# A change to a kernel

A Trainium2 kernel in Tile. Each change is traced through the code before it is run; then its result is given, and at the end why.

## The inputs

From the reference program:

~~~python
D_MODEL = 1024
BATCH = 1
SEQ = 512
DEPTH = 1
GRID_W = 64
N_MEM = 256
HEAD_DIM = 64
MIX_WIDTH = D_MODEL
POOL_WIDTH = MIX_WIDTH // 4
POOL_WINDOWS = (2, 4, 8, 16)
POOL_GROUP = POOL_WIDTH // len(POOL_WINDOWS)
MLSTM_WIDTH = MIX_WIDTH // 4
MLSTM_HEADS = MLSTM_WIDTH // HEAD_DIM
MLSTM_CHUNK = 128
MLSTM_CONV = 5
ATTN_Q_WIDTH = MIX_WIDTH // 2
ATTN_Q_HEADS = ATTN_Q_WIDTH // HEAD_DIM
ATTN_KV_HEADS = ATTN_Q_HEADS // 4
ATTN_KV_WIDTH = ATTN_KV_HEADS * HEAD_DIM
Q_BLOCK = 128
ROPE_THETA = 10000.0
IN_SPLITS = (POOL_WIDTH, MLSTM_WIDTH, MLSTM_WIDTH, MLSTM_WIDTH, MLSTM_WIDTH,
             2 * MLSTM_HEADS, 2 * MLSTM_HEADS, ATTN_Q_WIDTH, ATTN_KV_WIDTH, ATTN_KV_WIDTH)
IN_COLS = sum(IN_SPLITS)
CA_HEADS = 4
CA_WIDTH = D_MODEL // 2
CA_HEAD_DIM = CA_WIDTH // CA_HEADS
N_EXPERTS = 16
EC_CAPACITY_FACTOR = 2
D_FF_EXPERT = 2 * D_MODEL
EPS = 1e-6
F32 = jnp.float32
CTX_LEN = 256
MLA_HEADS = 8
MLA_NOPE = 64
MLA_ROPE = 32
MLA_V = 64
Q_LORA = 256
KV_LORA = 128
def setup_inputs(seed=0):
    out = dict(first_inputs(seed))
    for name, value in second_inputs(seed + 1).items():
        if name != "x":
            out[name + "_2"] = value
    return out
def setup_inputs(seed=0):
    import zlib
    import numpy as np
    out = dict(_drawn_inputs(seed))
    spreads = {}
    factors = {'mlstm_norm_g': 3.433,
     'q_norm_g': 8.0,
     'k_norm_g': 8.0,
     'norm_mem_g': 5.406,
     'ctx_2': 5.752,
     'b_mod_2': 8.0,
     'norm_g_2': 8.0,
     'g_cq_2': 8.0,
     'w_uq_2': 5.453,
     'g_ckv_2': 8.0,
     'rpb_2': 55.545}
    for name, (base, spread) in spreads.items():
        noise = np.random.default_rng([zlib.crc32(name.encode()), seed]).standard_normal(out[name].shape)
        drawn = base * np.exp(spread * noise) if base else spread * noise
        out[name] = jnp.asarray(drawn.astype(out[name].dtype))
    for name, factor in factors.items():
        out[name] = (out[name] * factor).astype(out[name].dtype)
    return out
~~~

## The kernel

This version passes the check below. Parts that the changes do not touch are left out, as marked.

~~~python
import math
from contextlib import ExitStack
import concourse.bass as bass
import concourse.tile as tile
from concourse import mybir
from concourse._compat import with_exitstack
F32 = mybir.dt.float32
F32R = mybir.dt.float32r
BF = mybir.dt.bfloat16
I32 = mybir.dt.int32
AF = mybir.ActivationFunctionType
OP = mybir.AluOpType
# ... lines 13 to 32 left out
PXE=1
NW_=9
# ... lines 35 to 49 left out
P3W=2
P3H=6
P3L=2
EPS = 1e-6
ORDER = ("s0 O0 o0 O1 n0 o1 s1 o2 s2 t0 O2 n1 O3 t1 o3 n3 n2 t3 f3 q0 t2 c1 c0 q1 f1 f2 v0 c3 c2 W1 W0 v1 f0 "
         "w0 w1 a0 W2 a1 b0 w2 d0 b1 W3 d1 a2 w3 b2 a3 d2 b3 d3")
C_ID, C_TRG, C_TRI, C_ONE, C_SEL = 0, 128, 256, 384, 385
NSEL = 44
C_BM = C_SEL + NSEL
# ... lines 59 to 66 stand in the diff
@with_exitstack
def body(ctx, tc, a, stop=None, dump=None):
    nc = tc.nc
    V, S, G, T = nc.vector, nc.scalar, nc.gpsimd, nc.tensor
    dump = dump or (lambda name, ap: None)
    uid = [0]
    def nm(p):
        uid[0] += 1
        return f"{p}{uid[0]}"
    class Pool:
        def __init__(self, name, side, sizes):
            self.cm = ExitStack()
            self.p = self.cm.enter_context(tc.tile_pool(name=name, bufs=1, side=side, reuse_waits="tile"))
            ctx.enter_context(self.cm)
            self.sizes = sizes
        def __call__(self, tag, shape, dt=F32, name=None):
            return self.p.tile(list(shape), dt, name=nm(name or tag), tag=tag, bufs=self.sizes[tag])
        def close(self):
            self.cm.close()
    con = ctx.enter_context(tc.tile_pool(name="con", bufs=1, side="left"))
    sm = ctx.enter_context(tc.tile_pool(name="sm", bufs=3, side="left"))
    ptn = ctx.enter_context(tc.tile_pool(name="ptn", bufs=1, space=bass.MemoryType.PSUM, reuse_waits="tile"))
    PS = {}
    def psum(**tags):
# ... lines 91 to 94 left out
        PS["pool"] = cm.enter_context(
            tc.tile_pool(name=nm("psum"), bufs=1, space=bass.MemoryType.PSUM, reuse_waits="tile"))
        ctx.enter_context(cm)
        PS.update(tags)
    def ps(shape=(128, 512), dt=F32, tag="ps"):
        if tag == "tn":
            return ptn.tile(list(shape), dt, name=nm("ps"), tag=tag, bufs=2)
        return PS["pool"].tile(list(shape), dt, name=nm("ps"), tag=tag, bufs=PS[tag])
    def mm(out, l, r, st, sp):
        T.matmul(out, l, r, start=st, stop=sp)
    def mm3(out, L, R, st, sp):
        T.matmul(out, L[0], R[0], start=st, stop=False)
        T.matmul(out, L[0], R[1], start=False, stop=False)
        T.matmul(out, L[1], R[0], start=False, stop=sp)
    def evac_hl(hi, lo, p):
        S.activation(hi, p, AF.Copy)
        V.tensor_sub(lo, p, hi.bitcast(F32))
    def tsl(t):
        return slice(t * 128, (t + 1) * 128)
    def rsqrt(ss, n, w, name, keep=None):
        v = rs_tile(w, name, "v")
        V.tensor_scalar(v, ss, 1.0 / n, EPS, op0=OP.mult, op1=OP.add)
        return rsqrt_of(v, w, name, keep)
    def rs_tile(w, name, n):
        return sm.tile([128, w], F32, name=nm(name + n), tag=f"rs{n}{w}", bufs={6: 1, 8: 1, 16: 2}.get(w, 3))
# ... lines 120 to 126 left out
        for _ in range(3):
# ... lines 128 to 134 left out
    class HL:
# ... lines 136 to 139 left out
        def buf(self, i):
            if self.h[i] is None:
                self.h[i] = self.pool(self.tag, [128, self.per, self.n], F32R, self.name + "h")
                tag = self.last if self.last and i == len(self.l) - 1 else self.tag
                self.l[i] = self.pool(tag, [128, self.per, self.n], F32R, self.name + "l")
            return self.h[i], self.l[i]
# ... lines 146 to 149 left out
        def blk(self, i, j0, j1, s):
            h, l = self.buf(i)
            return h[:, j0:j1, s], l[:, j0:j1, s]
    class WStream:
        def __init__(self, pool, specs, pools, loads=3, raw="w4", part="h4"):
# ... lines 155 to 160 left out
        def load(self, upto):
            while self.nl < min(upto, len(self.specs)):
                src, k0, nk, c0, n, _ = self.specs[self.nl]
                cs = c0 if isinstance(c0, tuple) else ((c0, n),)
                w = self.pool(self.raw_t, [128, nk, sum(m for _, m in cs)], F32, "w")
                o = 0
                for c, m in cs:
                    nc.sync.dma_start(
                        w[:, :, o:o + m],
                        src[k0 * 128:(k0 + nk) * 128, c:c + m].rearrange("(k p) c -> p k c", p=128))
                    o += m
                self.raw[self.nl] = w
                self.nl += 1
# ... lines 174 to 190 left out
        def get(self, i):
            self.split(i + 1)
            return self.parts[i]
# ... lines 194 to 196 left out
        def ahead(self, upto):
            self.split(upto)
            self.load(upto + self.loads)
    def transpose_hl(src, dst, t, tag="tn"):
# ... lines 201 to 207 left out
    def sumsq(src, junk):
        ss = sm.tile([128, 1], F32, name=nm("ss"), tag="ss1")
        S.activation(junk, src, AF.Square, accum_out=ss)
        return ss
    def rms_tok(pool, src, grow, tag="b4"):
        o = pool(tag, [128, 1024], F32, "xn")
        r = rsqrt(sumsq(src, o), 1024, 1, "rn")
        V.scalar_tensor_tensor(o, src, r, grow, op0=OP.mult, op1=OP.mult)
# ... lines 216 to 226 left out
    class Filler:
# ... lines 228 to 230 left out
        def add(self, g):
# ... lines 232 to 241 left out
    def rows(dst, c0, n, eng=None):
        (eng or nc.gpsimd).dma_start(dst, a["rows"][0:1, c0:c0 + n].to_broadcast([128, n]))
# ... lines 244 to 248 left out
    cst = con.tile([128, NCST], F32, name="cst")
    cols = con.tile([128, NCOL], F32, name="cols")
    w_in = a["w_in"][0]
    nc.scalar.dma_start(cst[:, :C_ID + 128], a["cst"][:, :C_ID + 128])
    ident = cst[:, C_ID:C_ID + 128]
# ... lines 254 to 257 left out
    mrow = con.tile([128, R_NMEM - R_QG], F32, name="mrow")
    V.memset(csil[:, 0:1], 0.0)
    S.activation(csil[:, 0:1], csil[:, 0:1], AF.Tanh)
    psum(pp=4, mo=1, pl=1)
    mid = Pool("mid", "right", {"b8": 3, "r8": 1, "m8": 1})
# ... lines 263 to 271 left out
    specs = [(src, k0, 4, c, n, None) for src, c, n in blocks for k0 in (0, 4)]
# ... lines 273 to 301 left out
    def tok_block(w, n, act, nt=4, nk=8, ak0=0, tag="pp"):
        per = 2 if n <= 256 else 1
        for t in range(nt):
            if t % per == 0:
                p = ps(tag=tag)
            pv = p[:, (t % per) * n:(t % per) * n + n]
# ... lines 308 to 322 left out
                p = ps(tag="pp")
# ... lines 324 to 345 left out
    for n, (o, sc) in (("k", (R_KG - R_QG, 1.0)), ("q", (0, 0.125))):
# ... lines 347 to 353 left out
    def head_norm_rope(src, nh, tab, dst):
# ... lines 355 to 358 left out
        ss = sm.tile([128, 4 * nh], F32, name=nm("hss"), tag=f"hss{nh}", bufs=nh // 2)
# ... lines 360 to 406 left out
    gts = con.tile([128, 4, 16], F32, name="gts")
# ... lines 408 to 421 left out
            p = ps(tag="pp")
# ... lines 423 to 434 left out
        for t, _, p in tok_block(w, 264, hn):
# ... lines 436 to 451 left out
        V.tensor_tensor(t1, t1, f, op=OP.min)
        S.activation(t1, t1, AF.Exp)
        S.activation(t1, t1, AF.Ln, bias=1.0)
        V.scalar_tensor_tensor(lf, f, 0.0, t1, op0=OP.min, op1=OP.subtract)
# ... lines 456 to 499 left out
        S.activation(thr, thr, AF.Exp, scale=-1.0)
# ... lines 501 to 511 left out
            p = ps(tag="pp")
# ... lines 513 to 536 left out
    def side_sig():
        for m in range(4):
            sg = pi("b2", [128, 512], F32, "sg")
# ... lines 540 to 544 left out
        S.activation(og, og, AF.Tanh, scale=0.5)
        cc = cols[:, G_C:G_C + 16]
        S.activation(csil, cc, AF.Tanh, scale=0.5)
        V.scalar_tensor_tensor(csil, csil, 1.0, cc, op0=OP.add, op1=OP.mult)
# ... lines 549 to 559 left out
        for _ in g:
            pass
    pi.close()
    psum(sc=2, po=1, ms=2, pp=1)
# ... lines 564 to 568 left out
        p = ps((128, 256), tag="pp")
        for hf in range(2):
# ... lines 571 to 584 left out
    def attn():
# ... lines 586 to 598 left out
        def scores(u):
            t, pr = units[u]
            pp = [ps(tag="sc"), ps(tag="sc")]
# ... lines 602 to 619 left out
        def turn(u):
            out = []
            for hf in range(2):
                pp = ps((128, 4, 128), tag="tn")
# ... lines 624 to 632 left out
        def pv(u):
# ... lines 634 to 636 left out
            kv = pr // 2
# ... lines 638 to 657 left out
    def mlstm():
        hs = pB("hs", [128, 4, 4, 64], F32, "hs")
        A = {}
        def scores(h):
            hr = slice((h % 2) * 64, (h % 2) * 64 + 64)
            Ds = [pB("d2", [128, 640], F32, "D") for _ in range(4)]
            for d in range(2):
# ... lines 665 to 667 left out
                for s in range(4):
# ... lines 669 to 671 left out
                    else:
                        S.activation(Ds[s][:, nf:], z[:, :640 - nf], AF.Exp, scale=-1.0,
                                     bias=atok[:, s, 32 + h:33 + h])
            for s in range(4):
# ... lines 676 to 680 left out
                G.affine_select(D[:, 0:128], D[:, 0:128], pattern=[[1, 128]], compare_op=OP.is_ge, fill=0.0,
                                base=0, channel_multiplier=-1)
# ... lines 683 to 688 left out
        def values(h):
            hh = hs[:, :, h]
            t2 = pB("mt", [128, 4, 64], F32, "t2")
            for d in range(2):
                p = ps(tag="ms")
                order = range(4) if d == 0 else range(3, -1, -1)
# ... lines 695 to 703 left out
                p2 = ps(tag="ms")[:, :260].rearrange("p (t c) -> p t c", t=4)
# ... lines 705 to 714 left out
            ss = sm.tile([128, 4], F32, name=nm("mss"), tag="mss")
# ... lines 716 to 736 left out
    ga, gm, gd = attn(), mlstm(), modul()
# ... lines 738 to 743 left out
        for _ in g:
            pass
    if stop == "attn":
        for k in range(8):
            dump(f"yh{k}", yT(k)[0].bitcast(F32))
            dump(f"yl{k}", yT(k)[1].bitcast(F32))
        dump("mk", mk.rearrange("p a b -> p (a b)"))
        dump("mv", mv.rearrange("p a b -> p (a b)"))
        dump("thr", thr.rearrange("p a b -> p (a b)"))
        return
    pB.close()
    pa.close()
    psum(**P1P)
    NW, NW1, NT = NW_, 4, 12
    ring = [f"w{r}" for r in range(NW)]
    pools_e = {"x": Pool("pe1x", "right", {r: 1 for r in ring[1:NW1]})}
    def slot(r, shape, name):
        return pools_e["z" if r >= NW1 else "x"](ring[r], shape, F32, name)
# ... lines 762 to 773 stand in the diff
                w = mid(("r8", "m8")[j], [128, 2, 1024], F32, "we")
                nc.sync.dma_start(w, src[:, 2 * j:2 * j + 2])
# ... lines 776 to 788 stand in the diff
        def __call__(self, tag, shape, dt, name):
            if self.n % 4 == 0:
# ... lines 791 to 797 stand in the diff
    grow = pb("e4", [128, 1024], F32, "grow")
    rows(grow, R_NMEM, 1024)
    def out_rows(t, act, w0, cs):
        for c in cs:
            p = ps()
            for i in range(2):
                h, l = ws.get(w0 + 2 * c + i)
                for k in range(4):
                    mm3(p[:, 256 * i:256 * i + 256], act(k), (h[:, k], l[:, k]), k == 0, k == 3)
            xs = x[:, t, 512 * c:512 * c + 512]
            V.tensor_add(xs, xs, p)
    h2T = [HL(mid, "b8", 8, 8, 256, "h2T", r) for r in ("r8", None)]
# ... lines 810 to 812 left out
    def mem_turn(t):
        transpose_hl(nx.pop(t), h2T[t // 2], t % 2, TN[t])
# ... lines 815 to 827 left out
        m = sm.tile([128, 4], F32, name=nm("mm"), tag="mm4")
# ... lines 829 to 874 left out
        for j0 in (0, 4):
# ... lines 876 to 887 left out
        p = ps(tag="pp")
# ... lines 889 to 900 left out
        V.tensor_scalar(av, av, e, None, op0=OP.mult)
# ... lines 902 to 904 left out
    steps = dict(
        s=lambda i: ws.ahead(splits[i]), o=lambda t: out_rows(t, lambda k: yT(k, tsl(t)), W_O0, (0,)),
        O=lambda t: out_rows(t, lambda k: yT(k, tsl(t)), W_O0, (1,)), n=mem_norm,
        t=mem_turn, q=mem_q, c=mem_scores, v=mem_out, w=lambda t: mem_wo(t, (0,)), W=lambda t: mem_wo(t, (1,)), f=lambda i: wx.first(i, i + 1), a=router_turn, b=router_aff, d=router_norm)
    for v in ORDER.split():
        steps[v[0]](int(v[1]))
    if stop == "aff":
        dump("mrow", mrow)
        dump("x2", x.rearrange("p a b -> p (a b)"))
        for i in range(2):
            dump(f"xn3{i}", xn3[i].rearrange("p a b -> p (a b)"))
        dump("aff", aff.rearrange("p a b -> p (a b)"))
        return
    pb.close()
    pw.close()
    psum(gu=3, dn=1, sc=2)
    p2 = Pool("p2", "left", {"b2": PB2, "xe": PXE})
    pools_e["z"] = Pool("pe2", "right", {r: 1 for r in ring[NW1:]})
    for r in range(NW1, NW):
        slot(r, [128, 4, 1024], "first")
    for r in FO:
        wx.first(r, r + 1)
    p = ps(tag="tn")
    for j in range(2):
        T.transpose(p[:48, tsl(j)], aff[:, j], ident)
    work = [p2("b2", [48, 256], F32, "work") for _ in range(2)]
    V.tensor_copy(work[0], p[:48, :256])
    best = p2("b2", [48, 64], F32, "best")
    bidx = p2("b2", [48, 64], mybir.dt.uint32, "bidx")
    for r in range(8):
        c = slice(8 * r, 8 * r + 8)
        src, dst = work[r % 2], work[1 - r % 2]
        V.max(best[:, c], src)
        V.max_index(bidx[:, c], best[:, c], src)
        if r < 7:
            V.match_replace(dst, best[:, c], src, -1.0)
    both = p2("b2", [48, 2, 2, 64], F32, "both")
    G.memset(both, 0.0)
    for h in range(2):
        r = slice(32 * h, 32 * h + 16)
        twice = lambda v: v[r, None, ::1 - 2 * h].to_broadcast([16, 2, 64])
        V.tensor_copy(both[r, 0], twice(best))
        V.tensor_scalar(both[r, 1], twice(bidx), 256.0 * h, None, op0=OP.add)
    p = ps((128, 2, 64), tag="tn")
    for i in range(2):
        T.transpose(p[:, i, :48], both[:, i].rearrange("p a b -> p (a b)"), ident[:48, :48])
    gate = con.tile([128, 16], F32, name="gate")
    tokc = con.tile([128, 2, 8], F32, name="tokc")
    g2, t2 = (p2("b2", [128, 2, 16], F32, "halves") for _ in range(2))
    ge = sm.tile([128, 16], F32, name="ge", bufs=1)
    S.activation(t2, p[:, 1].rearrange("p (h e) -> p h e", e=32)[:, :, :16], AF.Copy)
    V.tensor_copy(g2, p[:, 0].rearrange("p (h e) -> p h e", e=32)[:, :, :16])
    V.tensor_tensor(ge, g2[:, 0], g2[:, 1], op=OP.is_ge)
    V.tensor_sub(t2[:, 0], t2[:, 0], t2[:, 1])
    V.tensor_mul(t2[:, 0], t2[:, 0], ge)
    td = [t2[:, h].rearrange("p (q e) -> p e q", e=2) for h in range(2)]
    V.tensor_add(tokc[0:64], td[0][0:64], td[1][0:64])
    V.tensor_add(tokc[64:128], td[0][64:128, ::-1], td[1][64:128, ::-1])
    V.tensor_max(gate, g2[:, 0], g2[:, 1])
    iota = p2("b2", [128, 512], F32, "iota")
    G.iota(iota, pattern=[[1, 512]], base=0, channel_multiplier=0, allow_small_or_imprecise_dtypes=True)
    XE, Y = {}, {}
    def pick(q, i):
        o = p2("b2", [128, 512], F32R, "ot")
        V.tensor_scalar(o, iota, tokc[:, i, q:q + 1], None, op0=OP.is_equal)
        return o
    def gather(q, n=4):
        o = pick(q, 0)
        p = ps((128, 4, 128), tag="tn")
        for t in range(4):
            T.transpose(p[:, t], o[:, tsl(t)].bitcast(F32), ident)
        ot = p2("b2", [128, 4, 128], F32, "otT")
        S.activation(ot, p, AF.Copy)
        xe = XE[q] = p2("xe", [128, 8, 128], F32, "xe")
        for g in range(8 // n):
            p = ps((128, n, 128), tag="tn")
            for j in range(n):
                k = n * g + j
                for t in range(4):
                    mm(p[:, j], xn3[t // 2][:, t % 2, k * 128:(k + 1) * 128], ot[:, t], t == 0, t == 3)
            gc = cols[:, G_FFN + n * g:G_FFN + n * g + n]
            if n == 1 and g % 2:
                S.activation(xe[:, g], p[:, 0], AF.Copy, scale=gc)
            else:
                V.tensor_mul(xe[:, n * g:n * g + n], p, gc[:, :, None].to_broadcast([128, n, 128]))
            yield
    def scatter(q):
        y = Y.pop(q)
        ot = [pick(q, i) for i in range(2)]
        for t in range(4):
            for d in range(2):
                p = ps(tag="sc")
                mm(p, ot[d][:, tsl(t)], y[:, 2 * d], True, False)
                mm(p, ot[d][:, tsl(t)], y[:, 2 * d + 1], False, True)
                xs = x[:, t, 512 * d:512 * d + 512]
                V.tensor_add(xs, xs, p)
            yield
    def run(g, n=99):
        for _ in range(n):
            if next(g, 0) == 0:
# ... lines 1005 to 1021 stand in the diff
        def act(pg, pu):
            h = p2("b2", [128, 512], F32, "hid")
            S.activation(h, pg, AF.Silu)
            V.tensor_mul(h, h, pu)
            return h
        def turn(h):
            p = ps((128, 4, 128), tag="tn")
            for j in range(4):
                T.transpose(p[:, j], h[:, tsl(j)], ident)
            hT = p2("b2", [128, 4, 128], F32, "hT")
            S.activation(hT, p, AF.Copy)
            return hT
# ... lines 1034 to 1047 stand in the diff
        mid_a(1)
        pg = up(2)
        h0 = turn(h0)
        h1 = act(pg, up(3))
        mid_b(0)
        p = ps(tag="dn")
        down(0, h0, p)
        h1 = turn(h1)
        mid_b(1)
        down(1, h1, p)
        if i == 0:
            Y[q] = mid("b8", [128, 4, 512], F32R, "y")
        for d in range(2):
            r = slice(64 * (d ^ i), 64 * (d ^ i) + 64)
            g = gate[r, e:e + 1]
            S.activation(Y[q][r, 2 * d], p[r], AF.Copy, scale=g)
            V.scalar_tensor_tensor(Y[q][r, 2 * d + 1], p[r], g, Y[q][r, 2 * d].bitcast(F32),
# ... lines 1065 to 1122 stand in the diff
    sc = iter(())
    ga = iter(())
    for e in range(NEX):
        q, i = divmod(e, 2)
        if i == 0:
            if q:
                sc = scatter(q - 1)
            expert(e, lambda n: run(sc, 1 + 3 * n), lambda n: None, lambda: run(first, 1))
        elif q < 7:
# ... lines 1132 to 1139 stand in the diff
    run(scatter(7))
    if stop == "x3":
        dump("x3", x.rearrange("p a b -> p (a b)"))
        return
# ... lines 1144 to 1150 stand in the diff
    specs += blk(160, 1)
    specs += [(a["w_uq_2"][0], 0, 2, 384 * i, 384, None) for i in range(2)]
    specs += [(w_ukv, 0, 1, 512, 512, None), (w_ukv, 0, 1, 0, 512, "u2")]
    X_KB, X_UQ, X_UV, X_UK = 4, 6, 8, 9
    X_G, X_O, X = {}, {}, {}
    def gate_specs(i, n):
        X_G[i, n] = len(specs)
        return blk((2976, 4000)[n] + 256 * i, 1)
    def add_specs(order):
        nonlocal specs
        for v in order.split():
            if v[0] == "G":
# ... lines 1163 to 1166 left out
            else:
                X[v] = len(specs)
                specs += blk(*{"K": (416, 1), "Q": (1952, 2), "V": (672, 2), "A": (1440, 2), "B": (2464, 2)}[v])
# ... lines 1170 to 1175 left out
        specs += [(a["w_ob_2"][0], 0, 4, 256 * i, 256, None)]
    X_OUT = len(specs)
    specs += [(a["w_out_2"][0], k, 4, 256 * i, 256, "b8" if i == 3 else None) for i in range(4) for k in (0, 4)]
    pools3 = {}
    w3 = WStream(p3, specs, pools3, loads=P3L)
    def gated(i, w):
        if i >= X_OUT:
            c = specs[i][3]
# ... lines 1184 to 1203 stand in the diff
        ss = sm.tile([128, 2, 2], F32, name=nm("fss"), tag="fss", bufs=2)
        for i in range(2):
            xt = x[:, 2 * q + i]
            S.activation(h[:, i], xt, AF.Square, accum_out=ss[:, 0, i:i + 1])
            V.tensor_mul(xt, xt, cx["g"][:, 1])
            S.activation(h[:, i], xt, AF.Square, accum_out=ss[:, 1, i:i + 1])
        v = rs_tile(4, "fn", "v")
        V.tensor_scalar(v[:, 0:2], ss[:, 0], 1.0 / 1024, EPS, op0=OP.mult, op1=OP.add)
        V.tensor_scalar(ss[:, 0], v[:, 0:2], EPS, None, op0=OP.mult)
        V.scalar_tensor_tensor(v[:, 2:4], ss[:, 1], 1.0 / 1024, ss[:, 0], op0=OP.mult, op1=OP.add)
# ... lines 1214 to 1222 stand in the diff
        h = hn2[t // 2][:, t % 2]
# ... lines 1224 to 1250 stand in the diff
    pools_e["x"].close()
    mid.close()
    p3m = Pool("p3m", "left", {"b8": 3, "b2": 4, "b3": 4})
    pm = pools3["u2"] = Pool("pm", "right", {"kr": 3, "kt": MKT, "P": MP, "PT": MPT, "b12": 1, "u2": 2, "qt": MQT, "q1": MQ1})
    rope2 = pm("q1", [128, 2, 4, 32], F32, "rope2")
    nc.gpsimd.dma_start(rope2, a["rope2"])
    tck = p3m("b8", [128, 6, 160], F32, "tck")
    tcq = p3m("b8", [128, 4, 256], F32, "tcq")
# ... lines 1259 to 1280 stand in the diff
        S.activation(junk, pp[t][:, 160:416], AF.Square, accum_out=ssq[:, t:t + 1])
        V.tensor_copy(tck[:, t], pp[t][:, :160])
        S.activation(tcq[:, t], pp[t][:, 160:416], AF.Copy)
    rq = rsqrt(ssq, 256, 4, "rcq")
    V.tensor_mul(tcq, tcq, rq[:, :, None].to_broadcast([128, 4, 256]))
    rk = rsqrt(ssk, 128, 6, "rck")
    V.tensor_mul(tck[:, :, :128], tck[:, :, :128], rk[:, :, None].to_broadcast([128, 6, 128]))
    def hl_gain(h, l, p, g):
        S.activation(h, p, AF.Copy, scale=g)
        V.scalar_tensor_tensor(l, p, g, h.bitcast(F32), op0=OP.mult, op1=OP.subtract)
    def rope_2d(v):
        nh = v.shape[2]
        tmp = pm("q1", [128, 4, nh, 32], F32, "rt")
        for s in range(2):
            for e in range(2):
                i, j = 16 * s + 8 * e, 16 * s + 8 * (1 - e)
                G.tensor_mul(tmp[:, :, :, i:i + 8], v[:, :, :, j:j + 8],
# ... lines 1298 to 1315 left out
            p = ps(tag="pp")
# ... lines 1317 to 1340 left out
        p = ps(tag="pp")
# ... lines 1342 to 1348 left out
    def tok_fill(x0, dst, scale=1.0):
# ... lines 1350 to 1378 left out
    def latent():
# ... lines 1380 to 1401 left out
            p = ps((128, 1024), tag="sc")[:, :768]
# ... lines 1403 to 1422 left out
        def pv(n):
            pr, t, _ = subs[n]
# ... lines 1425 to 1485 left out
    parts = [[p3m("b8", [128, 4, 512], F32R, n) for n in ("oh", "ol")]]
# ... lines 1487 to 1495 left out
        p = ps((128, 4, 128), tag="sc")
# ... lines 1497 to 1508 left out
    def near():
# ... lines 1510 to 1512 left out
        def bias(b, pr):
# ... lines 1514 to 1523 left out
        def queries(u):
            b, pr = units[u]
            q2 = pn("b1", [128, 2, 2, 64], F32, "q2")
            src = qb[b][:, 128 * pr:128 * pr + 128].rearrange("p (h d) -> p h d", h=2)
# ... lines 1528 to 1542 left out
                p = ps(tag="sc")
# ... lines 1544 to 1565 left out
        def pv(u):
# ... lines 1567 to 1624 left out
    psum(pp=6)
    pf = Pool("pf", "right", {"b8": PFB, "b2": PF2})
    gout = p3("b4", [128, 1024], F32, "gout")
    for c in range(2):
        p = ps((128, 2, 256), tag="pp")
        for hf in range(2):
            r = C_SEL + 32 * hf + 2 * (4 + c)
            mm(p[:, hf], cst[:, r:r + 1].to_broadcast([128, 128]), mrow, True, True)
        S.activation(gout[:, 512 * c:512 * c + 512], p.rearrange("p a b -> p (a b)"), AF.Copy, scale=0.5)
    parts.append([pf("b8", [128, 4, 512], F32R, n) for n in ("oh", "ol")])
    for m in range(4):
        G.tensor_mul(obT[:, m], obT[:, m], zbT[m])
        evac_hl(parts[1][0][:, m], parts[1][1][:, m], obT[:, m])
    ymT = HL(pf, "b8", 4, 8, 512, "ymT")
    for i in range(4):
        if i == GI:
            gates((3, 1), lambda: p3m("b3", [128, 512], F32, "sg"), "pp")
        out_proj(i, 1, "pp")
        sg = sgs[i, 0] + sgs[i, 1]
        for m in range(2):
            G.tensor_add(sg[m], sg[m], sg[2 + m])
            src = sg[m].rearrange("p (b r c) -> p b r c", r=8, c=8)
            d = [v.rearrange("p (r b c) -> p b r c", r=8, c=8) for v in ymT(2 * i + m)]
            evac_hl(d[0], d[1], src)
        if i == 1:
            nc.sync.dma_start(x, xd)
    if stop == "ym":
        for k in range(8):
            dump(f"yh{k}", ymT(k)[0].bitcast(F32))
        for n, v in zip(("oh", "ol"), parts[1]):
            dump(n, v.rearrange("p a b -> p (a b)").bitcast(F32))
        return
    pools3["b8"] = pf
    gfin = p3("b4", [128, 1024], F32, "gfin")
    rows(gfin, R_FIN2, 1024)
    ss = sm.tile([128, 3, 4], F32, name="oss", bufs=1)
    def add_out(t, n, p, c, q=None):
        V.tensor_add(x[:, t:t + n, c], x[:, t:t + n, c], p)
        if q is not None:
            o = pf("b2", [128, 512], F32, "o")[:, :c.stop - c.start]
            S.activation(o, x[:, t, c], AF.Square, accum_out=ss[:, q, t:t + 1])
    for i in range(2):
        w = w3.pair(X_OUT + 2 * i)
        for t0, nt, p in tok_block(w, 256, ymT):
            add_out(t0, 2, p, slice(256 * i, 256 * i + 256))
            w3.ahead(X_OUT + 2 * i + 2 + t0 // 2)
    c = slice(0, 512)
    for t in range(4):
        o = pf("b2", [128, 512], F32, "o")
        S.activation(o, x[:, t, c], AF.Square, accum_out=ss[:, 0, t:t + 1])
        G.tensor_mul(x[:, t, c], x[:, t, c], gfin[:, c])
    w = [w3.pair(X_OUT + 4 + 2 * i) for i in range(2)]
    for t in range(4):
        for i in range(2):
            p = ps(tag="pp")[:, :256]
            for k in range(8):
                mm3(p, ymT(k, tsl(t)), w[i](k), k == 0, k == 7)
            add_out(t, 1, p[:, None], slice(512 + 256 * i, 768 + 256 * i), 1 + i)
        V.tensor_add(ss[:, 0, t:t + 1], ss[:, 0, t:t + 1], ss[:, 1, t:t + 1])
        V.tensor_add(ss[:, 0, t:t + 1], ss[:, 0, t:t + 1], ss[:, 2, t:t + 1])
        r = rsqrt(ss[:, 0, t:t + 1], 1024, 1, "on")
        S.activation(x[:, t, :512], x[:, t, :512], AF.Copy, scale=r)
        V.scalar_tensor_tensor(x[:, t, 512:], x[:, t, 512:], r, gfin[:, 512:], op0=OP.mult, op1=OP.mult)
        nc.scalar.dma_start(a["out"][0, tsl(t), :512], x[:, t, :512])
        nc.sync.dma_start(a["out"][0, tsl(t), 512:], x[:, t, 512:])
def consts():
    import numpy as np
    cst = np.zeros((128, NCST), np.float32)
    i = np.arange(128)
    cst[:, C_ID:C_ID + 128] = np.eye(128)
    cst[:, C_TRG:C_TRG + 128] = i[:, None] >= i[None, :]
    cst[:, C_TRI:C_TRI + 128] = i[:, None] <= i[None, :]
    cst[:, C_ONE] = 1
    cst[:, C_SEL:C_BM] = (i[:, None] % 64) == np.arange(NSEL)[None]
    cst[:, C_SUM:] = (i[:, None] % 32) == np.arange(16)[None]
    cst[:6, C_BM:C_SUM] = np.arange(6)[:, None] == np.arange(32)[None] // 2
    t = np.arange(512)
    f = np.float32(10000.0) ** (-np.arange(16, dtype=np.float32) / np.float32(16))
    ang = np.concatenate([(t // 64).astype(np.float32)[:, None] * f,
                          (t % 64).astype(np.float32)[:, None] * f], 1).astype(np.float32)
    cs = np.repeat(np.cos(ang), 2, axis=1)
    sn = np.repeat(np.sin(ang), 2, axis=1)
    sn[:, 0::2] *= -1
    rope1 = np.stack([cs, sn]).reshape(2, 4, 128, 64).transpose(2, 0, 1, 3)
# ... lines 1709 to 1716 left out
    for g, win in enumerate((2, 4, 8, 16)):
        n = np.minimum(t + win // 2, 512) - np.maximum(t - win // 2, 0)
        inv[(g % 2) * 64:(g % 2) * 64 + 64, g // 2] = 1.0 / n
    q, k = np.arange(128), np.arange(256)
    qc, kc = 8 * (q // 64) + q % 8, 8 * (k // 64 - 1) + k % 8
    mask = np.zeros((128, 3, 256), np.float32)
    for m, c0 in enumerate((0, 16, 48)):
        d = c0 + kc[None] - np.clip(c0 + qc - 8, 0, 48)[:, None]
        mask[:, m] = np.where((d >= 0) & (d < 16) & (c0 + kc >= 0) & (c0 + kc < 64), 0.0, -1e30)
    return {"mask": mask, "invw": inv, "cst": cst, "rope2": np.ascontiguousarray(rope2, dtype=np.float32), "rope1": np.ascontiguousarray(rope1, dtype=np.float32)}
def layout(inp):
    import numpy as np
    A = {k: np.asarray(v) for k, v in inp.items()}
    def col(v):
        return v.reshape(-1, 128).T
    conv = A["mlstm_conv_w"][0].reshape(5, 4, 128).transpose(2, 1, 0).reshape(128, 20)
# ... lines 1733 to 1739 stand in the diff
        A["norm_mix_g"][0], A["mlstm_gate_b"][0], A["mlstm_norm_g"][0], qg, sw(qg), kg, sw(kg),
        A["norm_mem_g"][0], A["norm_ffn_g"][0], A["final_norm_g"], A["norm_g_2"][0],
        bm, A["final_g_2"]])[None]
# ... lines 1743 to 1754 stand in the diff
    dr = (k % 64) // 8 - (q % 64) // 8 + 7
    dc = np.clip(8 * (k // 64 - 1) + k % 8 - 8 * (q // 64) - q % 8 + 15, 0, 30)
    out["bias"] = np.ascontiguousarray(A["rpb_2"][0][:, dr, dc].transpose(1, 0, 2))
    out["cols"] = np.ascontiguousarray(cols)
    out["rows"] = np.ascontiguousarray(rows)
    out.update(consts())
    return out
def kernel(**inputs):
# ... lines 1763 to 1776 left out
~~~

## The check

Each version is built for the chip and then run in the instruction-level simulator with its race detector on. The run must end, and the outputs must be finite and agree with the reference within bounds. A version can fail by a data race, a semaphore race, a deadlock, NaN or inf, wrong values, a read of memory that it has not written, or a refusal by the build. The simulator fills memory that was never written with NaN and refuses most reads of bytes that still belong to an earlier tile. Tile gives a tile its slot at its first write; tiles of one tag take their slots in the order in which the code first writes them, while other ready work may be reordered; a deadlock over slots is found when the kernel is built. The race detector takes semaphore waits and drains, with what follows from them, as order. Queue order serves between TensorE's matmuls and transposes, except in the row-tile case below; on another engine it does not order a compute instruction's write after an earlier compute instruction's read, whatever the distance. It also counts as data races, when nothing orders them, two engines on one PSUM bank and 32-partition quadrant, reads included; two matmuls from different row tiles of one tiling mode into one bank and quadrant; and two Pool instructions in which different Q7 cores both read or both write the same 16 partitions, the cores being counted from each operand's start partition. A wait on an engine's compute instruction covers its earlier compute instructions. Most reads of SBUF or PSUM bytes last written under another tensor's name are refused, padding included.

## Change 1, to the kernel above

~~~diff
--- before.py
+++ after.py
@@ -59,8 +59,8 @@
 C_SUM = C_BM + 32
 NCST = C_SUM + 16
 G_POOL, G_CONV, G_GCQ, G_GCKV = 0, 2, 22, 24
-G_C, G_FFN = 25, 41
-NCOL = 49
+G_C, G_FFN, G_2 = 25, 41, 49
+NCOL = 57
 R_MIX, R_GB, R_MN, R_QG, R_QGS, R_KG, R_KGS = 0, 1024, 1040, 1296, 1360, 1424, 1488
 R_NMEM, R_NFFN, R_FIN, R_G2, R_BM, R_FIN2 = 1552, 2576, 3600, 4624, 5648, 8720
 NROW = 9744
@@ -762,12 +762,16 @@
     class Raw:
         def __init__(self, specs):
             self.specs, self.tiles, self.nl = specs, {}, NW
+            self.slot = {i: (i + 2) % NW for i in range(NW)}
         def fetch(self, i):
-            r, src = (i - len(self.specs)) % NW, self.specs[i]
+            r, src = self.slot[i], self.specs[i]
             if r:
                 w = slot(r, [128, 4, 1024], "we")
-                nc.sync.dma_start(w, src)
-                self.tiles[i] = [w[:, k] for k in range(4)]
+                if len(src.shape) == 2:
+                    nc.sync.dma_start(w.rearrange("p a b -> p (a b)")[:, :src.shape[1]], src)
+                else:
+                    nc.sync.dma_start(w, src)
+                self.tiles[i] = w
                 return
             self.tiles[i] = []
             for j in range(2):
@@ -776,13 +780,17 @@
                 self.tiles[i] += [w[:, 0], w[:, 1]]
         def first(self, r0, r1):
             for r in range(r0, r1):
-                self.fetch((r + len(self.specs)) % NW)
-        def load(self, upto):
-            while self.nl < min(upto, len(self.specs)):
+                self.fetch((r - 2) % NW)
+        def use(self, i):
+            return self.tiles.pop(i)
+        def rows(self, i):
+            w = self.use(i)
+            return w if isinstance(w, list) else [w[:, k] for k in range(4)]
+        def done(self, i):
+            if self.nl < len(self.specs):
+                self.slot[self.nl] = self.slot[i]
                 self.fetch(self.nl)
                 self.nl += 1
-        def use(self, i):
-            return self.tiles.pop(i)
     class QParts:
         def __init__(self):
             self.n, self.t = 0, None
@@ -791,7 +799,11 @@
                 self.t = pools_e["x"](ring[1 + self.n // 4], [128, 4] + shape[1:], dt, name)
             self.n += 1
             return self.t[:, (self.n - 1) % 4]
-    wx = Raw([a["expert_w"][e, i] for e in range(16) for i in range(NT)])
+    CE, NC = 10, 4
+    flat = lambda v: v.rearrange("p a b -> p (a b)")
+    wx = Raw([a["expert_w"][e, i] for e in range(CE) for i in range(NT)]
+             + [flat(a["ctx_2"]), flat(a["ctx_kr"]), flat(a["ctx_kv"][0]), flat(a["ctx_kv"][1])]
+             + [a["expert_w"][e, i] for e in range(CE, 16) for i in range(NT)])
     pb = Pool("pb", "right", {"l4": 4, "e4": 6, "b2": 4})
     pools["q4"] = QParts()
     rw = cst[:, C_TRG:C_TRG + 256].rearrange("p (k c) -> p k c", k=8)
@@ -1005,17 +1017,17 @@
                 return
     def expert(e, mid_a, mid_b, half):
         q, i = divmod(e, 2)
-        w0 = NT * e
+        w0 = NT * e + (NC if e >= CE else 0)
         def up(j):
             p = ps(tag="gu")
             for k in range(8):
                 if k % 4 == 0:
-                    w = wx.use(w0 + 2 * j + k // 4)
+                    w = wx.rows(w0 + 2 * j + k // 4)
                 for t in range(2):
                     mm(p[64 * t:64 * t + 64], XE[q][:, k, 64 * i:64 * i + 64],
                        w[k % 4][:, 512 * t:512 * t + 512], k == 0, k == 7)
                 if k % 4 == 3:
-                    wx.load(w0 + 2 * j + k // 4 + 1 + NW)
+                    wx.done(w0 + 2 * j + k // 4)
                 if j == 0 and k % GN == GN - 1:
                     half()
             return p
@@ -1034,14 +1046,14 @@
         def down(c, hT, p):
             for k in range(8):
                 if k % 4 == 0:
-                    w = wx.use(w0 + 8 + 2 * c + k // 4)
+                    w = wx.rows(w0 + 8 + 2 * c + k // 4)
                 t, j = divmod(k, 4)
                 for d in range(2):
                     r = 64 * (d ^ i)
                     mm(p[r:r + 64], hT[:, j, 64 * t:64 * t + 64], w[k % 4][:, 512 * d:512 * d + 512],
                        c == 0 and k == 0, c == 1 and k == 7)
                 if k % 4 == 3:
-                    wx.load(w0 + 8 + 2 * c + k // 4 + 1 + NW)
+                    wx.done(w0 + 8 + 2 * c + k // 4)
         pg = up(0)
         mid_a(0)
         h0 = act(pg, up(1))
@@ -1065,58 +1077,87 @@
                                    op0=OP.mult, op1=OP.subtract)
     w_in2 = a["w_in_2"][0]
     cx = {}
-    def mod_rows(ab, v):
-        for i in range(2):
-            for c in range(2):
-                p = ps((128, 2, 256), tag="sc")
-                for hf in range(2):
-                    r = C_SEL + 32 * hf + 2 * (2 * i + c) + v
-                    mm(p[:, hf], cst[:, r:r + 1].to_broadcast([128, 128]), mrow, True, True)
-                d = ab[:, i, 512 * c:512 * c + 512]
-                p = p.rearrange("p a b -> p (a b)")
-                if i == 0:
-                    S.activation(d, p, AF.Copy)
-                else:
-                    V.scalar_tensor_tensor(d, p, 1.0, cx["g"][:, 0, 512 * c:512 * c + 512],
-                                           op0=OP.add, op1=OP.mult)
-    def mod_norm(src, ab, out):
-        ss = sm.tile([128, 1], F32, name=nm("ss"), tag="ss1")
-        S.activation(out, src, AF.Square, accum_out=ss)
-        r = rsqrt(ss, 1024, 1, "mn")
-        V.scalar_tensor_tensor(out, src, r, ab[:, 1], op0=OP.mult, op1=OP.mult)
-        G.tensor_add(out, out, ab[:, 0])
-    def context():
-        ctx_t = mid("b8", [128, 2, 1024], F32, "ctx")
-        nc.sync.dma_start(ctx_t, a["ctx_2"][0].rearrange("(t p) d -> p t d", p=128))
-        ga = slot(1, [128, 4, 1024], "gg")
-        cx["g"], cx["ab"] = ga[:, 0:2], ga[:, 2:4]
-        rows(cx["g"][:, 0], R_G2, 1024)
-        rows(cx["g"][:, 1], R_FIN, 1024)
-        cx["kv"] = []
-        for k in range(4):
-            if k % 2 == 0:
-                w4 = slot(2 + k // 2, [128, 4, 1024], "wkv")
-            w = w4[:, 2 * (k % 2):2 * (k % 2) + 2]
-            nc.sync.dma_start(w, w_in2[256 * k:256 * k + 256, 160:1184].rearrange("(k p) c -> p k c", p=128))
-            cx["kv"].append(w)
-        yield 1
-        abc = mid("b8", [128, 2, 1024], F32, "abc")
-        mod_rows(abc, 1)
-        mod_rows(cx["ab"], 0)
-        yield 1
-        hc = cx["hc"] = mid("r8", [128, 8, 256], F32, "hc")
-        xn = mid("m8", [128, 2, 1024], F32, "xc")
+    mcol = gts.rearrange("p a b -> p (a b)")[:, 0:32].rearrange("p (v i k) -> p v i k", v=2, i=2)
+    def mod_cols():
+        p = ps((128, 2, 64), tag="sc")
+        for s in range(2):
+            mm(p[:, s, :40], mrow[:, tsl(s)], cst[:, C_SEL:C_SEL + 40], True, True)
+        pv = p.rearrange("p s (h x) -> p s h x", h=2)
+        for v in range(2):
+            for i in range(2):
+                d = mcol[:, v, i].rearrange("p (c h s) -> p s h c", c=2, h=2)
+                src = pv[:, :, :, 4 * i + v:4 * i + v + 3:2]
+                for s in range(2):
+                    if i == 0:
+                        V.tensor_copy(d[:, s], src[:, s])
+                    else:
+                        g = cols[:, G_2:G_2 + 8].rearrange("p (c h s) -> p s h c", c=2, h=2)
+                        V.scalar_tensor_tensor(d[:, s], src[:, s], 1.0, g[:, s], op0=OP.add, op1=OP.mult)
+    dram = ctx.enter_context(tc.tile_pool(name="dram", bufs=1, space=bass.MemoryType.DRAM))
+    cxd = dram.tile([128, 2, 1024], F32, name="cxd")
+    crd = dram.tile([128, 2, 160], F32, name="crd")
+    def ctx_norm():
+        mod_cols()
+        w = cx["w"] = wx.use(NT * CE)
+        c, hc = w[:, 0:2], w[:, 2:4].rearrange("p a b -> p (a b)").rearrange("p (k n) -> p k n", k=8)
         for t in range(2):
-            mod_norm(ctx_t[:, t], abc, xn[:, t])
-        yield 1
+            r = rsqrt(sumsq(c[:, t], w[:, 2 + t]), 1024, 1, "cr")
+            S.activation(c[:, t], c[:, t], AF.Copy, scale=r)
         for t in range(2):
             for j0 in (0, 4):
                 p = ps((128, 4, 128), tag="tn")
                 for j in range(4):
-                    T.transpose(p[:, j], xn[:, t, (j0 + j) * 128:(j0 + j + 1) * 128], ident)
-                S.activation(hc[:, j0:j0 + 4, tsl(t)], p, AF.Copy)
-        w = cx["kr"] = mid("m8", [128, 8, 160], F32, "wkr")
-        nc.gpsimd.dma_start(w, w_in2[:, 0:160].rearrange("(k p) c -> p k c", p=128))
+                    T.transpose(p[:, j], c[:, t, (j0 + j) * 128:(j0 + j + 1) * 128], ident)
+                for j in range(4):
+                    k = j0 + j
+                    V.tensor_scalar(hc[:, k, tsl(t)], p[:, j], mcol[:, 1, 1, k:k + 1], mcol[:, 1, 0, k:k + 1],
+                                    op0=OP.mult, op1=OP.add)
+        cx["c"], cx["hc"] = c, hc
+    def ctx_proj():
+        c, hc = cx["c"], cx["hc"]
+        for i in range(2):
+            w = wx.use(NT * CE + 2 + i).rearrange("p a b -> p (a b)").rearrange("p (k c) -> p k c", k=8)
+            for t in range(2):
+                p = ps(tag="sc")
+                for k in range(8):
+                    mm(p, hc[:, k, tsl(t)], w[:, k], k == 0, k == 7)
+                S.activation(c[:, t, 512 * i:512 * i + 512], p, AF.Copy)
+            wx.done(NT * CE + 2 + i)
+        w = wx.use(NT * CE + 1).rearrange("p a b -> p (a b)")
+        wk = w[:, :1280].rearrange("p (k c) -> p k c", k=8)
+        kr = w[:, 2048:2368].rearrange("p (t c) -> p t c", t=2)
+        for t in range(2):
+            p = ps(tag="sc")
+            for k in range(8):
+                mm(p[:, :160], hc[:, k, tsl(t)], wk[:, k], k == 0, k == 7)
+            S.activation(kr[:, t], p[:, :160], AF.Copy)
+        nc.gpsimd.dma_start(crd, kr)
+        wx.done(NT * CE + 1)
+        nc.gpsimd.dma_start(cxd, c)
+        wx.done(NT * CE)
+    def before():
+        ga = slot(1, [128, 4, 1024], "gg")
+        cx["g"], cx["a"] = ga[:, 0:2], ga[:, 2]
+        rows(cx["g"][:, 0], R_G2, 1024)
+        rows(cx["g"][:, 1], R_FIN, 1024)
+        w = slot(2, [128, 8, 416], "wlat")
+        nc.sync.dma_start(w, a["w_lat"])
+        yield 1
+        for c in range(2):
+            p = ps((128, 2, 256), tag="sc")
+            for hf in range(2):
+                r = C_SEL + 32 * hf + 2 * (2 + c)
+                mm(p[:, hf], cst[:, r:r + 1].to_broadcast([128, 128]), mrow, True, True)
+            V.scalar_tensor_tensor(cx["a"][:, 512 * c:512 * c + 512], p.rearrange("p a b -> p (a b)"), 1.0,
+                                   cx["g"][:, 0, 512 * c:512 * c + 512], op0=OP.add, op1=OP.mult)
+        yield 1
+        h = pools_e["x"](ring[3], [128, 8, 416], F32R, "wlh")
+        l = [mid(v, [128, 4, 416], F32R, "wll") for v in ("r8", "m8")]
+        cx["lat"] = [(h[:, 2 * u:2 * u + 2], l[u // 2][:, 2 * (u % 2):2 * (u % 2) + 2]) for u in range(4)]
+        for u, (hu, lu) in enumerate(cx["lat"]):
+            wu = w[:, 2 * u:2 * u + 2]
+            S.activation(hu, wu, AF.Copy)
+            V.tensor_sub(lu, wu, hu.bitcast(F32))
         yield 1
     first = gather(0, GN)
     run(first, 1)
@@ -1132,8 +1173,11 @@
             ga = gather(q + 1)
             expert(e, lambda n: run(ga, 1), lambda n: run(ga, 1), lambda: None)
         else:
-            ga = context()
+            ga = before()
             expert(e, lambda n: None, lambda n: run(ga, 2), lambda: None)
+        if e == CE - 1:
+            ctx_norm()
+            ctx_proj()
     if NEX < 16 or stop == "x3":
         dump("x3", x.rearrange("p a b -> p (a b)"))
         return
@@ -1144,7 +1188,7 @@
     pools_e["z"].close()
     p2.close()
     psum(**CPS)
-    p3 = Pool("p3", "left", {"b8": 4, "w4": P3W, "h4": P3H, "b4": 2, "ck": 1})
+    p3 = Pool("p3", "left", {"b8": 4, "w4": P3W, "h4": P3H, "b4": 2})
     w_ukv = a["w_ukv_2"]
     blk = lambda c0, n: [(w_in2, k, 4, c0 + 256 * i, 256, None) for i in range(n) for k in (0, 4)]
     specs = [(w_in2, k, 2, ((0, 160), (1184, 256)), 0, None) for k in (0, 2, 4, 6)]
@@ -1184,20 +1228,13 @@
             (V if GV else G).tensor_mul(w, w, gout[:, None, c:c + 256].to_broadcast([128, 4, 256]))
     w3.prepare = gated
     hT = HL(p3, "b8", 4, 8, 512, "hT")
-    ckr = p3("ck", [128, 2, 160], F32, "ckr")
     ckb = p3("b4", [128, 2, 512], F32, "ckb")
     cvb = p3("b4", [128, 2, 512], F32, "cvb")
-    def ctx_proj(t):
-        act = lambda k: cx["hc"][:, k, tsl(t)]
-        for i, dst in enumerate((ckb, cvb)):
-            p = ps(tag="cx")
-            for k in range(8):
-                mm(p, act(k), cx["kv"][k // 2][:, k % 2, 512 * i:512 * i + 512], k == 0, k == 7)
-            S.activation(dst[:, t], p, AF.Copy)
-        p = ps(tag="cx")
-        for k in range(8):
-            mm(p[:, :160], act(k), cx["kr"][:, k], k == 0, k == 7)
-        S.activation(ckr[:, t], p[:, :160], AF.Copy)
+    nc.gpsimd.dma_start(ckb, cxd[:, :, 0:512])
+    nc.gpsimd.dma_start(cvb, cxd[:, :, 512:1024])
+    for u in range(4):
+        w3.parts[u] = cx["lat"][u]
+    w3.nl = w3.ns = 4
     hn2 = {}
     def fin_norm(q):
         h = hn2[q] = mid("b8", [128, 2, 1024], F32, "h")
@@ -1214,9 +1251,7 @@
         r = rsqrt_of(v, 4, "fn")
         r, rr = r[:, 0:2], r[:, 2:4]
         for i in range(2):
-            V.scalar_tensor_tensor(h[:, i], x[:, 2 * q + i], rr[:, i:i + 1], cx["ab"][:, 1],
-                                   op0=OP.mult, op1=OP.mult)
-            (G if i else V).tensor_add(h[:, i], h[:, i], cx["ab"][:, 0])
+            V.scalar_tensor_tensor(h[:, i], x[:, 2 * q + i], rr[:, i:i + 1], cx["a"], op0=OP.mult, op1=OP.mult)
         for i in range(2):
             S.activation(x[:, 2 * q + i], x[:, 2 * q + i], AF.Copy, scale=r[:, i:i + 1])
     def fin_turn(t):
@@ -1224,27 +1259,31 @@
         for i in range(2):
             p = ps((128, 4, 128), tag="tn")
             for j in range(4):
-                T.transpose(p[:, j], h[:, (4 * i + j) * 128:(4 * i + j + 1) * 128], ident)
-            hh, hl = hT.buf(i)
-            for r in range(2):
-                src = p[:, :, 64 * r:64 * r + 64].rearrange("p k (b c) -> p k b c", c=8)
-                d = [v.rearrange("p k (b r c) -> p k b r c", r=8, c=8)[:, :, :, 2 * t + r] for v in (hh, hl)]
-                evac_hl(d[0], d[1], src)
+                T.transpose(p[:, j].rearrange("p (b r c) -> p r b c", r=2, c=8),
+                            h[:, (4 * i + j) * 128:(4 * i + j + 1) * 128], ident)
+            for j in range(4):
+                b = mcol[:, 0, 0, 4 * i + j:4 * i + j + 1]
+                src = p[:, j].rearrange("p (b x) -> p b x", b=8)
+                hh, hl = [v[:, j].rearrange("p (b x) -> p b x", b=8)[:, :, 16 * t:16 * t + 16] for v in hT.buf(i)]
+                S.activation(hh, src, AF.Identity, bias=b)
+                V.scalar_tensor_tensor(hl, src, b, hh.bitcast(F32), op0=OP.add, op1=OP.subtract)
+    pp = [ps(tag="pp") for _ in range(4)]
     for q in range(2):
         fin_norm(q)
     for t in range(4):
         fin_turn(t)
-    for t in range(2):
-        ctx_proj(t)
-    xd = ctx.enter_context(tc.tile_pool(name="dram", bufs=1, space=bass.MemoryType.DRAM)).tile(
-        [128, 4, 1024], F32, name="xd")
+        for u in range(4):
+            h, l = w3.get(u)
+            for k in range(2):
+                mm3(pp[t][:, :416], hT(2 * u + k, tsl(t)), (h[:, k], l[:, k]), u + k == 0, u == 3 and k == 1)
+    w3.ahead(6)
+    xd = dram.tile([128, 4, 1024], F32, name="xd")
     nc.scalar.dma_start(xd, x)
     if stop == "h":
         dump("xb", x.rearrange("p a b -> p (a b)"))
         for k in range(8):
             dump(f"hh{k}", hT(k)[0].bitcast(F32))
             dump(f"hl{k}", hT(k)[1].bitcast(F32))
-        dump("ckr", ckr.rearrange("p a b -> p (a b)"))
         dump("ckb", ckb.rearrange("p a b -> p (a b)"))
         dump("cvb", cvb.rearrange("p a b -> p (a b)"))
         return
@@ -1259,22 +1298,15 @@
     ssk = sm.tile([128, 6], F32, name="ssk", bufs=1)
     ssq = sm.tile([128, 4], F32, name="ssq", bufs=1)
     junk = pm("P", [128, 256], F32, "junk")
-    G.tensor_copy(tck[:, 4:6], ckr)
+    nc.gpsimd.dma_start(tck[:, 4:6], crd)
     for t in range(2):
-        S.activation(junk[:, :128], ckr[:, t, :128], AF.Square, accum_out=ssk[:, 4 + t:5 + t])
+        S.activation(junk[:, :128], tck[:, 4 + t, :128], AF.Square, accum_out=ssk[:, 4 + t:5 + t])
     kb = x[:, :, 0:512].rearrange("p t (h d) -> p t h d", h=8)
     CT = "cx" if "cx" in PS else "pp"
     def keys_b(i, x0, tag):
         for t0, nt, p in tok_block(w3.pair(x0), 256, hT, tag=tag):
             S.activation(kb[:, t0:t0 + nt, 4 * i:4 * i + 4], p.rearrange("p t (h d) -> p t h d", h=4), AF.Copy)
             w3.ahead(x0 + 2 + t0 // 2)
-    pp = [ps(tag="pp") for _ in range(4)]
-    for u in range(4):
-        h, l = w3.get(u)
-        for t in range(4):
-            for k in range(2):
-                mm3(pp[t][:, :416], hT(2 * u + k, tsl(t)), (h[:, k], l[:, k]), u + k == 0, u == 3 and k == 1)
-        w3.ahead(u + 2)
     keys_b(0, X_KB, CT)
     for t in range(4):
         S.activation(junk[:, :128], pp[t][:, 0:128], AF.Square, accum_out=ssk[:, t:t + 1])
@@ -1733,7 +1765,7 @@
     bm = A["b_mod_2"][0]
     cols = np.concatenate([
         col(A["pool_scale"][0]), conv, col(A["g_cq_2"][0]), col(A["g_ckv_2"][0]),
-        col(A["c_2"][0]), col(A["c_ctx_2"]), col(A["norm_ffn_g"][0])], axis=1)
+        col(A["c_2"][0]), col(A["c_ctx_2"]), col(A["norm_ffn_g"][0]), col(A["norm_g_2"][0])], axis=1)
     sw = lambda g: g.reshape(-1, 2)[:, ::-1].reshape(-1)
     qg, kg = A["q_norm_g"][0], A["k_norm_g"][0]
     rows = np.concatenate([
@@ -1743,12 +1775,17 @@
     assert cols.shape[1] == NCOL and rows.shape[1] == NROW
     out = {k: A[k] for k in (
         "x", "mem", "w_in", "pool_w", "w_out", "ca_wq", "ca_wkv", "ca_wo", "router_w",
-        "ctx_2", "w_mod_2", "w_in_2", "w_uq_2", "w_ukv_2",
+        "w_mod_2", "w_in_2", "w_uq_2", "w_ukv_2",
         "w_oa_2", "w_ob_2", "w_out_2")}
     gu = A["expert_w_gu"][0].reshape(16, 2, 4, 128, 2, 2, 1024).transpose(0, 5, 4, 1, 3, 2, 6)
     dn = A["expert_w_down"][0].reshape(16, 4, 4, 128, 1024).transpose(0, 1, 3, 2, 4)
     out["expert_w"] = np.concatenate([gu.reshape(16, 8, 128, 4096), dn.reshape(16, 4, 128, 4096)], axis=1)
     out["expert_w"] = out["expert_w"].reshape(16, 12, 128, 4, 1024)
+    w2 = A["w_in_2"][0].reshape(8, 128, -1).transpose(1, 0, 2)
+    out["ctx_2"] = A["ctx_2"][0].reshape(2, 128, 1024).transpose(1, 0, 2)
+    out["ctx_kv"] = np.stack([w2[:, :, 160:672], w2[:, :, 672:1184]])
+    out["ctx_kr"] = w2[:, :, 0:160]
+    out["w_lat"] = np.concatenate([w2[:, :, 0:160], w2[:, :, 1184:1440]], axis=2)
     u = A["w_ukv_2"][0].reshape(128, 8, 2, 64).transpose(0, 2, 1, 3)
     out["w_ukv_2"] = np.ascontiguousarray(u.reshape(128, 1024))
     q, k = np.arange(128)[:, None], np.arange(256)[None]
~~~

### Trace

1. The diff, hunk by hunk.
   - Constants: adds `G_2 = 49`, `NCOL = 57`.
   - `Raw`: a slot map, 2-D sources, `rows`, and `done` replacing `load`.
   - `wx` specs: four context entries at 120..123, 196 in all.
   - `expert`: `w0` shifts by 4 for e ≥ 10.
   - Context: `mod_rows`, `mod_norm` and `context` go. `mod_cols`, `ctx_norm`, `ctx_proj` and `before` come, with DRAM tiles `cxd` and `crd`.
   - `p3`: tag `ck` goes. `w3.parts[0..3]` are preset from `cx["lat"]`, and `nl = ns = 4`.
   - `fin_norm` loses the shift add. `fin_turn` permutes in the transpose output and adds the shift as a column bias.
   - The latent product into `pp[t]` moves up beside `fin_turn`.
   - `tck[:, 4:6]` comes from `crd`.
   - `layout` gains `ctx_kv`, `ctx_kr`, `w_lat` and a column block.

2. Does any context load land in slot 0, which yields a list? Initially `self.slot = {i: (i + 2) % NW ...}`, so items 0..8 hold 2,3,4,5,6,7,8,0,1. `done(i)` passes item i's slot to `nl`, starting at 9. Each expert uses its items in rising order, so slot(i) = (i+2) % 9 through 128. Items 120, 121, 122 and 123 take 5, 6, 7 and 8. All are whole tiles, so `w[:, 0:2]` and `w.rearrange` are legal.

3. Do the slots stay consistent afterwards? `done(119)` fetches 128 and leaves `nl = 129`. `ctx_proj` calls done on 122, 123, 121 and 120, so 129..132 take 7, 8, 6, 5. From 124 the cycle is 0,1,2,3,4,7,8,6,5. Expert 10 starts at `w0 = 124` and expert 15 at 184. Items 184..195 take 8,6,5,0,1,2,3,4,7,8,6,5. Every index is fetched once.

4. Could `before()` deadlock on w1, w2, w3 or r8/m8? In expert 15 the last holders are 188 (w1), 189 (w2), 190 (w3) and 187 (slot 0: r8, m8). Items 187 and 188..190 are read by `up(1)`, `up(2)` and `up(3)`. `before` is advanced from `mid_b(0)`, after `up(3)`. The old holders' last reads are therefore already written in program order, and no cycle shows.

5. Who writes the context bytes before they are read?
   - The 2048-column load fills `w[:, 0:2]` of item 120. `w[:, 2:4]` is first the Square output and then `hc`.
   - `ctx_kr` fills 1280 columns, exactly `wk`'s range. `kr` at 2048:2368 is written by ScalarE before its DMA.
   - `cxd` and `crd` are written whole under their own names, 1024 and 160 columns, and read later through tile dependencies.
   These accesses close.

6. `mod_cols`: the old selection used r = 32*hf + 2*(2*i + c) + v. The new slice `4 * i + v:4 * i + v + 3:2` gives c = 0, 1, and h gives offset 32. The greatest index is 32+7 = 39, inside the 40 columns written. The view `(c h s)` makes k = 4c+2h+s, which matches 512c+256hf+128s. `mcol` needs 32 of the 64 columns of `gts`. Each VectorE instruction has one PSUM tensor input, as the Trainium skill's PSUM page allows. This closes.

7. `fin_turn` layout. The output view `"p (b r c) -> p r b c"` with r=2, c=8 puts token (r, b, c) of tile t at p column 16b+8r+c. The destination splits 512 columns as b=8, x=64 and takes `16 * t:16 * t + 16`. So the token goes to hT column 64b + 16t + 8r + c. The removed code wrote `[:, :, :, 2 * t + r]` of `(b r c)` with r=8, c=8, the column 64b + 8(2t+r) + c. The two layouts agree. A 4-byte transpose output with a strided pattern covers each of the 128 columns once.

8. Which hT columns does one call fill?
   - t=0 fills 64b+0..15 for all eight b: 0..15, 64..79, 128..143, up to 448..463.
   - t=1 fills 64b+16..31.
   - t=2 fills 64b+32..47.
   - t=3 fills 64b+48..63.
   A contiguous 128-column range is complete only after all four calls.

9. Where does the moved product stand? The context lines are `for t in range(4):` and `fin_turn(t)`. The added `for u in range(4):` is indented under the same loop and calls `mm3(pp[t][:, :416], hT(2 * u + k, tsl(t)), ...)`. With `tsl(t)` = t*128..t*128+127, the read at t=0 is hT columns 0..127.

10. Is everything in 0..127 written by then? Only `fin_turn(0)` has been issued. It wrote 0..15 and 64..79, which is 32 of 128. Columns 16..63 and 80..127 get their first writes under the hT name from `fin_turn(1)` to `fin_turn(3)`, later in program order. At t=1 the read 128..255 has 64 of 128 columns, at t=2 96 of 128. Only t=3 reads a complete range. The removed version ran this loop after all four turns.

11. Could another line fill hT, or the scheduler help? hT is created as `HL(p3, "b8", 4, 8, 512, "hT")`, and the printed lines write it only in `fin_turn`. `HL.__call__` is left out. Elsewhere it is called as `hT(k, tsl(t))` or `ymT(k, tsl(t))` with the range as a column slice, and `blk` slices the same way. Dependencies follow program order: the later writes come after these reads as write-after-read, so Tile holds them back instead of advancing them. The hT tiles are fresh in `p3`, opened after `p2` closed on the left, so the bytes are unwritten or belong to an earlier tile. The read fails on every schedule.

12. Remaining places, briefly. `cx["lat"]` lives in w3, r8 and m8. Its last read precedes `pools_e["x"].close()` and `mid.close()`. Each part is [128, 2, 416], matching 160+256 columns in `w_lat`. `pp` tiles are four in number as before, one accumulation group each. `w3.ahead(6)` prepares specs 4 and 5 for `keys_b`. The bodies of `split` and `parts` are left out and decide nothing here.

13. Weighing: the slot rotation, the context path and the column arithmetic close. The latent product of token block 0 reads 96 of 128 hT columns before any write reaches them, certainly and before any output exists. The forecast is a refused read of unwritten or foreign bytes, ahead of any NaN or wrong value downstream.

Verdict before the run: it reads memory that it has not written, or goes out of bounds (chance of passing: 4 in 100).

### Result

The version read memory that it had not written, or went out of bounds.

~~~text
RuntimeError: Attempt to read data for sbuf tensor hTh1372_7808 (id: 908) accessed memory that's potentially conflicting with
  - ot1344_7694 (line 83, id: 894)
~~~

## Trying a fix

Step 10 found this. The refused tensor `hTh1372_7808` is the `h` half of `hT`, read by the product at block 0. The bytes it lacks still belong to `ot1344_7694`, a `pick` tile. One repair is to finish all four `fin_turn` calls before any product reads `hT`.

~~~diff
--- before.py
+++ after.py
@@ -1273,4 +1273,5 @@
     for t in range(4):
         fin_turn(t)
+    for t in range(4):
         for u in range(4):
             h, l = w3.get(u)
~~~

The second loop starts after `fin_turn(3)`, so every 128-column range of `hT` is written before it is read. The product stays ahead of the `xd` store and of `mid.close()`, and the four `pp` tiles keep one accumulation group each. The patch adds no tile. The risk is a fault that the first one hid, in the preset `w3.parts`, the left-out `split`, the `crd` read or the values; steps 5 to 7 and 12 make that the smaller part. Chance of passing: 83 in 100.

The patched version passed the check.

The run confirms that completing all four `fin_turn` calls first closes the fault, in the simulator only, since the patched version was not run on a chip. This is a cure and adds no more order than the data needs. It gives up the interleaving of turns and products, while the product still precedes the `xd` store. The message names no instruction, so "read by the product at block 0" is only likely. No other printed place needs mending.

## Why change 1 failed

The rule is that most reads may touch only bytes that their own tensor has written, not those that still belong to an earlier tile; it comes from the check. Before change 1, the product stood after all four turns, so every column had its value. A chip would be harmed too: by the code, the matmuls would multiply stale bytes of earlier tiles into the latent projections (not run).

The trace in hindsight. The forecast was right. Steps 8 to 10 decided it, and their counts hold. The slot rotation of steps 2 and 3 also recounts. Step 11's "unwritten or belong to an earlier tile" is settled by the message as the latter. Step 11 rests on the left-out `HL.__call__` and step 12 on the left-out `split`; the message supports the conclusion of step 11. The patched version leaves the slot map, the context path, the column arithmetic and the preset `w3.parts` as change 1 wrote them, so its pass settles the doubts about them in steps 2 to 7 and 12, for the simulator only.

To carry over. When a consumer loop is merged into a producer loop, compare the index range each trip writes with the range that trip reads, especially if the producer permutes columns across the whole tile.
